# A change to a kernel

A Trainium2 kernel in raw Bass. Each change is traced through the code before it is run; then its result is given, and at the end why.

## The inputs

From the reference program:

~~~python
D_MODEL = 1024
BATCH = 1
SEQ = 512
DEPTH = 2
DEC_BATCH = 8
DEC_SEQ = 1
PAST_LEN = 512
PAGE_SIZE = 128
D_MIX = D_MODEL
ATTN_WIDTH = D_MIX // 2
CONV_CH = D_MIX - ATTN_WIDTH
HEAD_DIM = 64
N_HEADS = ATTN_WIDTH // (2 * HEAD_DIM)
N_SUB = 2 * N_HEADS
V_DIM = 2 * HEAD_DIM
ROT_DIM = HEAD_DIM // 4
ROPE_THETA = 500000.0
CONV_W = 31
CONV_BUF = CONV_W - 1
N_GROUPS = 4
EXP_PER_GROUP = 4
N_EXPERTS = N_GROUPS * EXP_PER_GROUP
TOP_K = 2
D_EXPERT = D_MODEL // 2
Q_BLOCK = 128
EPS = 1e-6
D_IN = 3 * ATTN_WIDTH + 2 * CONV_CH
kernel_name = 'hymba_diffattn_conformer_hiermoe_step'
_drawn_inputs = setup_inputs
def setup_inputs(seed: int = 0) -> dict:
    key = jax.random.key(seed)
    ks = jax.random.split(key, 32)
    f = jnp.float32
    n_pages = PAST_LEN // PAGE_SIZE
    n_phys = (DEC_BATCH * n_pages * 5) // 4
    nrm = lambda k, shape, s: jax.random.normal(k, shape, f) * s
    perm = jax.random.permutation(ks[5], n_phys)[:DEC_BATCH * n_pages]
    return {
        'x_prompt': nrm(ks[0], (BATCH, SEQ, D_MODEL), 1.0),
        'x_sample': nrm(ks[1], (DEC_BATCH, DEC_SEQ, D_MODEL), 1.0),
        'cache_k': nrm(ks[2], (DEPTH, n_phys, PAGE_SIZE, N_SUB, HEAD_DIM), 1.0),
        'cache_v': nrm(ks[3], (DEPTH, n_phys, PAGE_SIZE, N_HEADS, V_DIM), 1.0),
        'state_conv': nrm(ks[4], (DEPTH, DEC_BATCH, CONV_BUF, CONV_CH), 0.5),
        'page_table': perm.reshape(DEC_BATCH, n_pages).astype(jnp.int32),
        'norm1_g': 1.0 + nrm(ks[6], (DEPTH, D_MODEL), 0.02),
        'w_in': nrm(ks[7], (DEPTH, D_MODEL, D_IN), D_MODEL ** -0.5),
        'q_norm_g': 1.0 + nrm(ks[8], (DEPTH, HEAD_DIM), 0.02),
        'k_norm_g': 1.0 + nrm(ks[9], (DEPTH, HEAD_DIM), 0.02),
        'lam_q1': nrm(ks[10], (DEPTH, HEAD_DIM), 0.1),
        'lam_k1': nrm(ks[11], (DEPTH, HEAD_DIM), 0.1),
        'lam_q2': nrm(ks[12], (DEPTH, HEAD_DIM), 0.1),
        'lam_k2': nrm(ks[13], (DEPTH, HEAD_DIM), 0.1),
        'subln_g': 1.0 + nrm(ks[14], (DEPTH, V_DIM), 0.02),
        'conv_w': nrm(ks[15], (DEPTH, CONV_W, CONV_CH), CONV_W ** -0.5),
        'conv_b': nrm(ks[16], (DEPTH, CONV_CH), 0.02),
        'conv_ln_g': 1.0 + nrm(ks[17], (DEPTH, CONV_CH), 0.02),
        'conv_ln_b': nrm(ks[18], (DEPTH, CONV_CH), 0.02),
        'w_out': nrm(ks[19], (DEPTH, D_MIX, D_MODEL), D_MIX ** -0.5),
        'norm2_g': 1.0 + nrm(ks[20], (DEPTH, D_MODEL), 0.02),
        'w_router_group': nrm(ks[21], (DEPTH, D_MODEL, N_GROUPS), D_MODEL ** -0.5),
        'w_router_expert': nrm(ks[22], (DEPTH, D_MODEL, N_EXPERTS), D_MODEL ** -0.5),
        'w_gate': nrm(ks[23], (DEPTH, N_EXPERTS, D_MODEL, D_EXPERT), D_MODEL ** -0.5),
        'w_up': nrm(ks[24], (DEPTH, N_EXPERTS, D_MODEL, D_EXPERT), D_MODEL ** -0.5),
        'w_down': nrm(ks[25], (DEPTH, N_EXPERTS, D_EXPERT, D_MODEL), D_EXPERT ** -0.5),
    }
def setup_inputs(seed=0):
    import zlib
    import numpy as np
    out = dict(_drawn_inputs(seed))
    spreads = {}
    factors = {'subln_g': 15.433,
     'conv_ln_g': 7.567,
     'conv_ln_b': 16.23,
     'q_norm_g': 4.775,
     'lam_q1': 2.728,
     'lam_k1': 3.981,
     'norm2_g': 7.205}
    for name, (base, spread) in spreads.items():
        noise = np.random.default_rng([zlib.crc32(name.encode()), seed]).standard_normal(out[name].shape)
        drawn = base * np.exp(spread * noise) if base else spread * noise
        out[name] = __import__('jax').numpy.asarray(drawn.astype(out[name].dtype))
    for name, factor in factors.items():
        out[name] = (out[name] * factor).astype(out[name].dtype)
    return out
~~~

## The kernel

This version passes the check below. Parts that the changes do not touch are left out, as marked.

~~~python
import math
from contextlib import ExitStack
import numpy as np
import concourse.bass as bass
from concourse import mybir
ALU = mybir.AluOpType
ACT = mybir.ActivationFunctionType
AX = mybir.AxisListType.X
F32 = mybir.dt.float32
BF16 = mybir.dt.bfloat16
I32 = mybir.dt.int32
U32 = mybir.dt.uint32
P = 128
D = 1024
KC = D // P
SEQ, DEC = 512, 8
TOK = SEQ + DEC
TILES = SEQ // P + 1
SAMPLE = TILES - 1
DEPTH = 2
HEADS, SUBS, HD, VD = 4, 8, 64, 128
AW = 512
# ... lines 23 to 26 left out
BUF = TAPS - 1
TAPS_STEP = 15
PAIR_STEP = 10
CH = 4
# ... lines 31 to 38 left out
SLOTS = 6
# ... lines 40 to 77 left out
def const_layout():
    at, out = 0, {}
    for name, width in (("ident", P), ("before", P), ("ones", P), ("causal", P), ("iota", P),
# ... lines 81 to 84 left out
                        ("tile_pay", TILES * 3), ("eps", 1), ("tie", EXPERTS), ("rank_at", EXPERTS), ("shift", EXPERTS), ("upper", 1), ("lower_pad", 1),
# ... lines 86 to 89 left out
def const_table():
# ... lines 91 to 99 left out
    put("ones", np.ones((P, P)))
# ... lines 101 to 122 left out
    put("in_seq", np.kron(np.eye(4), np.ones((BUF, 1))))
    put("fold", np.tile(np.eye(32), (4, 1)))
    put("pad_row", TOK + p[:, None])
    valid = np.ones((P, TILES))
# ... lines 127 to 136 left out
    put("eps", np.full((P, 1), EPS))
# ... lines 138 to 149 left out
    put("lower_pad", np.where(p < HALF, TOK + p, 0)[:, None])
    put("shift", np.tile(shift, (P, 1)))
    return c
def hybrid_step(nc, a, o, x_rows, xn_rows):
# ... lines 154 to 166 left out
    with ExitStack() as ctx:
# ... lines 168 to 171 left out
        x = sb("x", [P, TILES, D])
        feat = sb("feat", [P, KC, TOK])
        ring = sb("ring", [P, SLOTS, KC * AW])
        w_last = sb("w_last", [P, KC * AW])
        v_rows = sb("v_rows", [P, TILES, AW])
        qk_t = sb("qk_t", [P, 2, HEADS, AW])
        u_t = sb("u_t", [P, CH, BUF + SEQ])
        conv = sb("conv", [P, CH, TOK])
        probs = sb("probs", [P, 4, AW])
        const = sb("const", [P, const_width])
        def cs(name, rows=P):
            at, width = where[name]
            return const[0:rows, at:at + width]
        ident = cs("ident")
        ones = cs("ones")
        pages = x[:, 0:4, :].rearrange("p t n -> p (t n)").rearrange("p (s n) -> p s n", n=AW)
# ... lines 188 to 194 stand in the diff
        state = qk_t[0:4 * BUF, :, :, :].rearrange("p a h n -> p (a h) n")[:, 2:4, :]
        state_w = v_rows[0:4 * BUF, 3, :]
        conv_w_rows = v_rows[0:TAPS, 1, :]
        u_last = qk_t[0:BUF, 0, 0, :]
        u_new = qk_t[0:DEC, 0, 1, :]
        qk_new = qk_t[0:DEC, 0, 2, :]
        o_rows = u_t[:, 0, BUF:]
        o_sq = u_t[:, 1, BUF:]
        probs_flat = probs[:, :, :].rearrange("p s n -> p (s n)")
        s_dec = u_t[0:DEC * SUBS, 3, 0:PAST + 1]
        rs_conv = ring[:, 0, 0:TOK]
        sq_conv = u_t[:, :, BUF:]
        qk_flat = qk_t[:, :, :, :].rearrange("p a h n -> p (a h n)")
        xe = qk_flat[:, 0:2 * D].rearrange("p (s n) -> p s n", s=2)
        ye = qk_flat[:, 2 * D:4 * D].rearrange("p (s n) -> p s n", s=2)
        xe_t = probs_flat.rearrange("p (s c n) -> p s c n", s=2, n=P)
# ... lines 211 to 223 left out
        conv_w = sb("conv_w", [P, CH, TAPS])
        w_route = sb("w_route", [P, KC, GROUPS + EXPERTS])
        u_smp = sb("u_smp", [P, CH, DEC])
# ... lines 227 to 234 left out
        rope = ring[:, 4, 6 * AW:7 * AW].rearrange("p (s n) -> p s n", s=4)
# ... lines 236 to 268 left out
        bank = [pair_bank[i // 2][:, i % 2, :] for i in range(4)]
# ... lines 270 to 276 left out
        slots = [ring[:, s, :] for s in range(SLOTS)]
        slots.append(w_last[:, :])
        slots.append(x[:, 0:4, :].rearrange("p t n -> p (t n)"))
        slots.append(feat[:, :, :].rearrange("p k n -> p (k n)")[:, 0:KC * AW])
# ... lines 281 to 284 left out
        k_used = sem("k_used")
# ... lines 286 to 316 left out
        qkt_ok = sem("qkt_ok")
        rep_ps = sem("rep_ps")
        rep_ok = sem("rep_ok")
        prod_read = sem("prod_read")
# ... lines 321 to 325 left out
        at_ok = sem("at_ok")
        pv_ps = sem("pv_ps")
# ... lines 328 to 345 left out
        xc_ok = sem("xc_ok")
        csq_ok = sem("csq_ok")
        var_ps = sem("var_ps")
        std_ok = sem("std_ok")
# ... lines 350 to 430 left out
        def _(sp):
# ... lines 432 to 445 left out
            def layer_weights(s, l):
                if s < 5:
                    unit(w_in[l:l + 1, :, :, s * AW:(s + 1) * AW], s, 0, l)
# ... lines 449 to 451 left out
            for l in range(DEPTH):
                sp.wait_ge(layer_go, l + 1)
                sp.sem_inc(tick, 1)
                from_prompt, from_sampled = (prompt, sampled) if l == 0 else (x_rows[0:SEQ, :], x_rows[SEQ:TOK, :])
# ... lines 456 to 474 left out
                with sp.Fori(1, 4) as g:
                    for half in range(2):
                        sp.wait_ge(k_used, l * 8 + g * 2 + (half - 1))
# ... lines 478 to 480 left out
                for half in range(2):
                    sp.wait_ge(k_used, l * 8 + 7 + half)
# ... lines 483 to 485 left out
                sp.wait_ge(prod_read, l * 8 + 10)
# ... lines 487 to 548 left out
            sp.dma_start(o["y_prompt"].rearrange("b s d -> (b s) d"), x_rows[0:SEQ, :]).then_inc(final_out, 16)
            sp.dma_start(o["y_sample"].rearrange("b s d -> (b s) d"), x_rows[SEQ:TOK, :]).then_inc(final_out, 16)
# ... lines 551 to 556 left out
        def _(pe):
# ... lines 558 to 563 left out
            with pe.Fori(0, DEPTH) as l:
# ... lines 565 to 567 left out
                for c in range(CH):
# ... lines 569 to 584 left out
                for c in range(CH):
                    if c >= 2:
                        pe.wait_ge(u_ok, l * CH + c - 1)
                    for half in range(2):
# ... lines 589 to 591 left out
                        for k in range(KC):
                            w = ring[:, 3 + half, k * AW + c * P:k * AW + (c + 1) * P]
                            pe.matmul(main[:, :], w, feat[:, k, 0:SEQ], start=(k == 0), stop=(k == KC - 1))
                            mm = pe.matmul(smp, w, feat[:, k, SEQ:TOK], start=(k == 0), stop=(k == KC - 1))
                        if c == CH - 1:
                            mm.then_inc(slot_used[3 + half], 1)
                    if c == CH - 1:
                        pe.matmul(bank[6][0:1, 0:1], ones[:, 0:1], ones[:, 0:1], start=True, stop=True)\
# ... lines 600 to 603 left out
                for c in range(CH):
                    for j in range(2):
                        mm = pe.matmul(bank[7][:, c * DEC + 4 * j:c * DEC + 4 * j + 4],
                                       state[:, j, c * P:(c + 1) * P], cs("in_seq", 4 * BUF), start=True, stop=True)
                mm.then_inc(st_ps, 1)
                def qkv(i, ks=range(KC)):
                    t = order[i]
                    if i < 2:
                        pe.wait_ge(u_ok, l * CH + 3 + i)
# ... lines 613 to 617 left out
                    for k in ks:
                        for j in range(3):
                            if i == 0 and k == 0:
                                pe.wait_ge(slot_in[j], l * 16 * loads_of(j) + 16)
                            mm = pe.matmul(dst[j][rows_at(t, j), :], feat[:, k, cols(t)],
                                           ring[:, j, k * AW:(k + 1) * AW], start=(k == 0), stop=(k == KC - 1))
# ... lines 624 to 627 left out
                    if i == TILES - 1:
                        pe.wait_ge(rep_ok, l * DEC + 6)
                        mm = pe.matmul(bank[7][0:1, 0:1], ones[:, 0:1], ones[:, 0:1], start=True, stop=True)
                    mm.then_inc(qkv_ps, 1)
                def turn_qk(i):
                    pe.wait_ge(qk_ok, l * TILES + i + 1)
                    if i >= 2:
                        pe.wait_ge(qkt_ok, l * SAMPLE + i - 1)
# ... lines 636 to 639 left out
                def spread(b):
# ... lines 641 to 643 left out
                    else:
                        pe.wait_ge(rep_ok, l * DEC + b)
                    pe.matmul(bank[7][:, :], ident[32:32 + DEC, 32 + b:33 + b].to_broadcast([DEC, P]), q_smp,
                              start=True, stop=True).then_inc(rep_ps, 1)
                def turn_u():
                    pe.wait_ge(u_ok, l * CH + 4)
                    for c in range(CH):
                        turn(bank[5][0:BUF, c * P:(c + 1) * P], u_t[:, c, SEQ:SEQ + BUF], P)
                    for c in range(CH):
                        mm = turn(bank[6][0:DEC, c * P:(c + 1) * P], u_smp[:, c, :], P)
                    mm.then_inc(ut_ps, 1)
                qkv(0)
                qkv(1)
                spread(0)
                turn_u()
                def means():
                    pe.wait_ge(conv_ok, l * 2 + 2)
                    pe.wait_ge(qk_free, l * TILES + TILES - 1)
                    for c in range(CH):
                        pe.matmul(bank[2][:, :], ones, conv[:, c, 0:SEQ], start=(c == 0), stop=(c == CH - 1))
# ... lines 664 to 676 stand in the diff
                    qkv(i, range(KC // 2, KC))
                    if i == 2:
                        pe.wait_ge(ut_ok, l + 1)
                    if i == TILES - 1:
# ... lines 681 to 693 stand in the diff
                    if n >= 2:
                        pe.wait_ge(exp_ok, l * 16 + n - 1)
                    width = (qt + 1) * P
                    for j in range(2):
                        pe.matmul(bank[2 * (n % 2) + j][:, 0:width], qk_t[64 * j:64 * j + 64, 0, h, cols(qt)],
                                  qk_t[64 * j:64 * j + 64, 1, h, 0:width], start=True, stop=False)
                    for j in range(2):
                        mm = pe.matmul(bank[2 * (n % 2) + j][:, qt * P:width], ident, cs("causal"), start=False, stop=True)
                    mm.then_inc(s_ps, 1)
                def turn_att(n):
                    qt, h = items[n]
                    pe.wait_ge(a_ok, l * 16 + n + 1)
                    if n >= 1:
                        pe.wait_ge(at_ok, l * 16 + n)
                    if n == 0:
                        pe.wait_ge(v_ok, l * TILES + TILES)
# ... lines 710 to 712 left out
                def values(n):
                    qt, h = items[n]
                    pe.wait_ge(at_ok, l * 16 + n + 1)
                    if h == 0 and qt >= 1:
                        pe.wait_ge(o_ok, l * 2 * SAMPLE + 2 * qt - 1)
                    for c in range(qt + 1):
                        mm = pe.matmul(bank[6][:, h * P:(h + 1) * P], att_t[:, n % 2, c * P:(c + 1) * P],
                                       v_rows[:, c, h * P:(h + 1) * P], start=(c == 0), stop=(c == qt))
                    mm.then_inc(pv_ps, 1)
                def turn_o(qt):
                    pe.wait_ge(o_ok, l * 2 * SAMPLE + 2 * qt + 2)
                    if qt >= 1:
                        pe.wait_ge(ot_ok, l * SAMPLE + qt)
                    else:
                        pe.wait_ge(dec_m, l + 1)
                    for h in range(HEADS):
                        mm = turn(bank[7][:, h * P:(h + 1) * P], o_rows[:, h * P:(h + 1) * P], P)
# ... lines 730 to 735 stand in the diff
                    pe.matmul(bank[7][0:DEC * SUBS, 0:1], sn_x[:, :], ones[0:DEC, 0:1], start=True, stop=True)\
                        .then_inc(dec_s, 1)
                def sampled_weights():
                    pe.wait_ge(dec_c, l + 1)
                    for g in range(PAGES):
                        pe.matmul(bank[5][:, g * 32:(g + 1) * 32], s_dec[:, g * P:(g + 1) * P], c_dec[:, 0:32],
                                  start=True, stop=True)
                    pe.matmul(bank[5][0:DEC, P:P + 32], c_dec[:, 32:40], c_dec[:, 0:32], start=True, stop=True)\
                        .then_inc(dec_a, 1)
                def sampled_new_values():
                    pe.wait_ge(dec_ok, l + 1)
                    pe.sem_inc(pe_tick, 1)
                    pe.matmul(bank[5][0:DEC * HEADS, :], a_new, v_rows[0:DEC, SAMPLE, :], start=True, stop=False)
                def sampled_values(b):
                    for j in range(PAGES):
                        slot = (b % 2) * PAGES + j
                        pe.wait_ge(page_in[slot], l * 128 + (b // 2) * 16 + 80)
# ... lines 753 to 764 stand in the diff
                    if n % 4 == 2 and n > 4:
                        turn_o(n // 4 - 1)
                    if n == 5:
                        sampled_scores()
                    if n == 7:
                        sampled_weights()
                    if n == 8:
                        sampled_new_values()
                    if n >= 8:
                        sampled_values(n - 8)
                values(15)
                pe.wait_ge(exp_ok, l * 16 + 16)
                pe.matmul(bank[2][0:1, 0:1], ones[:, 0:1], ones[:, 0:1], start=True, stop=True).then_inc(dec_o, 1)
                def sampled_turn():
                    pe.wait_ge(dec_w, l + 1)
                    pe.sem_inc(pe_tick, 1)
                    for h in range(HEADS):
                        mm = pe.matmul(bank[4][:, h * 32:(h + 1) * 32], o_wide[:, h * P:(h + 1) * P], cs("fold"),
                                       start=True, stop=True)
                    mm.then_inc(dec_t, 1)
                def sampled_norms():
                    pe.wait_ge(dec_q, l + 1)
                    pe.matmul(bank[5][:, 0:32], ones, o_dec[:, 1, :], start=True, stop=True).then_inc(dec_r, 1)
                def project(t, ks):
# ... lines 789 to 797 left out
                    for k in ks:
                        w = ring[:, 5, :] if k < 4 else w_last
# ... lines 800 to 802 left out
                        for j in range(2):
                            mm = pe.matmul(bank[2 * (t % 2) + j][rows_at(t, j), :], feat[:, k, cols(t)],
                                           w[:, (k % 4) * D + j * AW:(k % 4) * D + (j + 1) * AW],
# ... lines 806 to 841 left out
                pe.matmul(bank[7][:, 0:width + EXPERTS], cs("before"), chosen, start=True, stop=True)
                for later in range(1, TILES + 1):
                    mm = pe.matmul(bank[7][:, later * EXPERTS:width + EXPERTS], ones,
# ... lines 845 to 872 left out
                def gate_or_up(u, j, ks=range(KC)):
# ... lines 874 to 886 left out
                    if ks[-1] == KC - 1:
                        pe.matmul(bank[7][0:1, 0:1], ones[:, 0:1], ones[:, 0:1], start=True, stop=True)\
# ... lines 889 to 894 left out
                def down(u, ks=range(FC)):
# ... lines 896 to 912 left out
                    if ks[-1] == FC - 1:
                        pe.matmul(bank[2 + 2 * b][0:1, 0:1], ones[:, 0:1], ones[:, 0:1], start=True, stop=True)\
# ... lines 915 to 980 left out
        def _(act):
            def root(out, ssum, scale, rows=P):
                return act.activation(out, ssum, ACT.Sqrt, bias=cs("eps", rows), scale=scale)
# ... lines 984 to 989 left out
            with act.Fori(0, DEPTH) as l:
                at_l = bass.ds(l, 1)
                act.activation(small[:, 20:21], cs("eps"), ACT.Sqrt)
                def square(t):
                    act.wait_ge(x_in[t], l * 16 + 16)
                    act.activation(feat[:, 2 * t:2 * t + 2, 0:AW], x[:, t, :].rearrange("p (s n) -> p s n", s=2), ACT.Square,
# ... lines 996 to 1012 left out
                for c in range(CH):
                    act.wait_ge(u_ps, l * CH + c + 1)
                    if c >= 2:
                        act.wait_ge(u_ok, l * CH + c - 1)
# ... lines 1017 to 1047 left out
                def keys_out(i):
                    t = order[i]
                    n = rows_of[t]
                    act.wait_ge(qk_ok, l * TILES + i + 1)
                    dst = k_sample[at_l] if t == SAMPLE else k_prompt[at_l][:, t]
                    act.dma_start(dst.rearrange("a p n -> (a p) n"), qk_rows[0:n, i % 2, 1, :]).then_inc(k_out[i % 2], 16)
                    if i >= 1:
                        act.wait_ge(qkt_ps, l * SAMPLE + i)
                        if i == 1:
                            act.wait_ge(u_out, l * 48 + 48)
                        for j in range(2):
                            last = act.activation(qk_t[:, j, :, cols(t)],
                                                  bank[5 + j][:, :].rearrange("p (h n) -> p h n", h=HEADS), ACT.Copy)
                        last.then_inc(qkt_ok, 1)
                def replicate(b):
                    act.wait_ge(rep_ps, l * DEC + b + 1)
                    if b >= 2:
                        act.wait_ge(k_used, l * DEC + b - 1)
                    act.activation(q_rep[:, b % 2, :], bank[7][:, :], ACT.Copy).then_inc(rep_ok, 1)
                squares(0)
                keys_out(0)
                squares(1)
                replicate(0)
                rows_of_u()
                replicate(1)
                def squares_of_conv():
                    act.wait_ge(xc_ok, l + 1)
                    for c in range(CH):
                        act.activation(sq_conv[:, c, :], conv[:, c, 0:SEQ], ACT.Square)
# ... lines 1077 to 1094 stand in the diff
                    act.wait_ge(max_ok, l * 16 + n + 1)
                    if n >= 2:
                        act.wait_ge(at_ps, l * 16 + n - 1)
                    for j in range(2):
                        last = act.activation(probs[:, 2 * (n % 2) + j, 0:width], bank[2 * (n % 2) + j][:, 0:width],
                                              ACT.Exp, bias=mx[:, n % 2, j:j + 1],
                                              accum_out=zs[:, n % 2, j:j + 1])
                    last.then_inc(exp_ok, 1)
                def weights_out(n):
# ... lines 1104 to 1111 stand in the diff
                def heads_out(qt):
                    act.wait_ge(ot_ps, l * SAMPLE + qt + 1)
                    act.activation(feat[:, 0:HEADS, cols(qt)], bank[7][:, :].rearrange("p (h n) -> p h n", h=HEADS),
# ... lines 1115 to 1124 stand in the diff
                                       accum_out=small[0:DEC * SUBS, 10:11]).then_inc(dec_e, 1)
                    if n % 4 == 2 and n > 4:
                        heads_out(n // 4 - 1)
                act.wait_ge(dec_o, l + 1)
                act.wait_ge(cn_ok, l * 2 + 2)
                for c in range(CH):
                    last = act.activation(feat[:, 4 + c, :], conv[:, c, :], ACT.Silu, bias=vec[:, LB + c:LB + c + 1],
                                          scale=vec[:, LG + c:LG + c + 1])
                last.then_inc(cat_ok, 1)
                act.activation(o_wide, bank[5][:, :], ACT.Copy).then_inc(dec_w, 1)
                heads_out(SAMPLE - 1)
                for t in range(TILES):
                    n = rows_of[t]
                    if t >= 1:
                        act.drain()
                    act.wait_ge(x2_ok, l * TILES + t + 1)
# ... lines 1141 to 1158 left out
                def y_half(u):
# ... lines 1160 to 1163 left out
                    act.activation(ye[:, u % 2, 0:F], bank[0][:, :], ACT.Copy, scale=gate[:, u:u + 1])\
# ... lines 1165 to 1177 left out
                with act.If(n_spill > 0):
                    with act.Fori(0, n_spill) as i:
# ... lines 1180 to 1186 left out
                        act.activation(ye[:, 0, 0:F], bank[0][:, :], ACT.Copy, scale=gate[:, UNITS:UNITS + 1])\
                            .then_inc(sp_y, 1)
        @block.gpsimd
        def _(pool):
            pool.dma_start(x_rows[TOK:TOK + P, :], a["x_prompt"].rearrange("b s d -> (b s) d")[0:P, :])\
                .then_inc(y_add, 16)
            pool.wait_ge(start_in, 16)
            with pool.Fori(0, DEPTH) as l:
                with pool.Fori(0, 4) as g:
                    for half in range(2):
                        for j in range(4):
                            pool.wait_ge(page_in[half * 4 + j], l * 128 + g * 16 + 16)
                        pool.wait_ge(rep_ok, l * DEC + g * 2 + (half + 1))
                        pool.wait_ge(prod_read, l * DEC + g * 2 + (half + 1))
                        pool.tensor_tensor(
                            qk_prod[:, half, :, :], pages[:, half * 4:half * 4 + 4, :],
                            q_rep[:, half:half + 1, :].to_broadcast([P, PAGES, AW]), ALU.mult)\
                            .then_inc(k_used, 1)
# ... lines 1205 to 1207 left out
                def gather(e):
# ... lines 1209 to 1214 left out
                    pool.indirect_dma_start(out=xe[:, b, :], out_offset=None, in_=xn_rows[:, :],
                                            in_offset=bass.IndirectOffsetOnAxis(ap=rows_g[:, e:e + 1], axis=0),
                                            bounds_check=TOK - 1, oob_is_err=False).then_inc(xe_in[b], 16)
# ... lines 1218 to 1240 left out
                with pool.If(n_spill > 0):
                    with pool.Fori(0, n_spill) as i:
# ... lines 1243 to 1245 left out
                        pool.indirect_dma_start(
                            out=xe[:, 0, :], out_offset=None, in_=xn_rows[:, :],
                            in_offset=bass.IndirectOffsetOnAxis(ap=rows_g[:, UNITS:UNITS + 1], axis=0),
                            bounds_check=TOK - 1, oob_is_err=False).then_inc(sp_xe, 16)
# ... lines 1250 to 1258 left out
        def _(v):
            def tt(out, in0, in1, op):
                return v.tensor_tensor(out, in0, in1, op)
            def rsqrt(out, ssum, n, scale, rows=P):
                m, r, t = tmp[0:rows, 0:n], out, newton[0:rows, 0:n]
                v.tensor_scalar(m, ssum, scale, EPS, ALU.mult, ALU.add)
# ... lines 1265 to 1277 left out
            v.sem_inc(prod_read, 2)
# ... lines 1279 to 1282 left out
            with v.Fori(0, DEPTH) as l:
                def squares_sum(t):
# ... lines 1285 to 1287 left out
                    junk = feat[0:n, 6:8, 0:AW] if t == SAMPLE else feat[0:n, 2 * t:2 * t + 2, 0:AW]
                    v.tensor_tensor_reduce(out=junk, in0=src, in1=src, scale=1.0, scalar=0.0,
# ... lines 1290 to 1309 left out
                v.tensor_copy(conv_w[:, :, :], bank[1][:, 0:CH * TAPS].rearrange("p (c w) -> p c w", c=CH))\
# ... lines 1311 to 1322 left out
                v.tensor_tensor_reduce(out=qk_prod[:, 0, 0, 0:HD], in0=lam_vec[:, 0, :], in1=lam_vec[:, 1, :],
                                       scale=1.0, scalar=0.0, op0=ALU.mult, op1=ALU.add, accum_out=small[:, 0:1])
                v.tensor_tensor_reduce(out=qk_prod[:, 0, 1, 0:HD], in0=lam_vec[:, 2, :], in1=lam_vec[:, 3, :],
                                       scale=1.0, scalar=0.0, op0=ALU.mult, op1=ALU.add, accum_out=small[:, 1:2])
# ... lines 1327 to 1332 left out
                def glu(c):
                    v.wait_ge(sig_ok, l * CH + c + 1)
                    tt(u_t[:, c, BUF:], bank[2 * (c % 2)][:, :], sig_rows[:, c % 2, :], ALU.mult)
                    tt(u_smp[:, c, :], bank[4 + c % 2][:, 0:DEC], sig_smp[:, c % 2, :], ALU.mult).then_inc(u_ok, 1)
                def convolve(c, first=0, last=(TAPS - 1) // TAPS_STEP):
                    acc = conv[:, c, 0:SEQ]
                    v.drain()
                    if first == 0:
                        v.tensor_scalar(acc, u_t[:, c, 0:SEQ], conv_w[:, c, 0:1], vec[:, CB + c:CB + c + 1],
                                        ALU.mult, ALU.add)
                        v.drain()
                    with v.Fori(first, last) as g:
                        for i in range(TAPS_STEP):
                            w = g * TAPS_STEP + (i + 1)
                            v.scalar_tensor_tensor(acc, u_t[:, c, bass.ds(w, SEQ)], conv_w[:, c, bass.ds(w, 1)], acc,
                                                   ALU.mult, ALU.add)
                            v.drain()
                def convolve_two(c, first, last):
                    v.drain()
                    if first == 0:
                        for k in (c, c + 1):
                            v.tensor_scalar(conv[:, k, 0:SEQ], u_t[:, k, 0:SEQ], conv_w[:, k, 0:1],
                                            vec[:, CB + k:CB + k + 1], ALU.mult, ALU.add)
                        v.drain()
                    with v.Fori(first, last) as g:
                        for i in range(PAIR_STEP):
                            w = g * PAIR_STEP + (i + 1)
                            for k in (c, c + 1):
                                v.scalar_tensor_tensor(conv[:, k, 0:SEQ], u_t[:, k, bass.ds(w, SEQ)],
                                                       conv_w[:, k, bass.ds(w, 1)], conv[:, k, 0:SEQ], ALU.mult, ALU.add)
                            v.drain()
                def rows_norm(i):
                    t = order[i]
                    n = rows_of[t]
                    v.wait_ge(qsq_ok, l * TILES + i + 1)
                    v.reciprocal(rs[0:n, 0:16], rs[0:n, 0:16])
                    v.drain()
                    if i >= 2:
                        v.wait_ge(k_out[i % 2], 16 * K_OUTS[i % 2] * l + 16 * (i // 2))
                    if i >= 3:
                        v.wait_ge(qkt_ps, l * SAMPLE + i - 2)
                    for j in range(2):
                        last = tt(qk_rows[0:n, i % 2, j, :].rearrange("p (h d) -> p h d", d=HD),
                                  bank[2 * (i % 2) + j][rows_at(t, j), :].rearrange("p (h d) -> p h d", d=HD),
                                  rs[0:n, 8 * j:8 * j + 8].unsqueeze(2).to_broadcast([n, SUBS, HD]), ALU.mult)
                    last.then_inc(qk_free, 1)
                    v.drain()
                    for j in range(2):
                        q4 = qk_rows[0:n, i % 2, j, :].rearrange("p (h d) -> p h d", d=HD)
                        tt(q4, q4, head_rows[0:n, j:j + 1, :].to_broadcast([n, SUBS, HD]), ALU.mult)
                    v.drain()
                    both = qk_rows[0:n, i % 2, :, :].rearrange("p s (h d) -> p (s h) d", d=HD)
                    x1, x2 = both[:, :, 0:ROT], both[:, :, ROT:2 * ROT]
                    tab = [cs(name)[0:n, t * ROT:(t + 1) * ROT].unsqueeze(1).to_broadcast([n, 16, ROT])
                           for name in ("cos", "sin")]
                    r = [rope[0:n, j, :].rearrange("p (h d) -> p h d", d=ROT) for j in range(4)]
                    tt(r[0], x1, tab[0], ALU.mult)
                    tt(r[1], x2, tab[1], ALU.mult)
                    tt(r[2], x2, tab[0], ALU.mult)
                    tt(r[3], x1, tab[1], ALU.mult)
                    v.drain()
                    tt(x1, r[0], r[1], ALU.subtract)
                    tt(x2, r[2], r[3], ALU.add)
                    v.drain().then_inc(qk_ok, 1)
                def centre():
                    v.wait_ge(mean_ps, l + 1)
                    v.scalar_tensor_tensor(conv[:, :, 0:SEQ], bank[2][:, :].unsqueeze(1).to_broadcast([P, CH, SEQ]),
                                           -1.0 / AW, conv[:, :, 0:SEQ], ALU.mult, ALU.add)
                    v.scalar_tensor_tensor(conv[:, :, SEQ:TOK],
                                           bank[3][:, 0:DEC].unsqueeze(1).to_broadcast([P, CH, DEC]),
                                           -1.0 / AW, conv[:, :, SEQ:TOK], ALU.mult, ALU.add).then_inc(xc_ok, 1)
                def inverse_of_conv():
                    v.wait_ge(std_ok, l + 1)
                    v.reciprocal(rs_conv, rs_conv)
# ... lines 1407 to 1418 stand in the diff
                v.tensor_scalar(head_rows[:, 0, :], head_rows[:, 0, :], SCALE, None, ALU.mult)
                glu(0)
                convolve(0)
                glu(1)
                glu(2)
                convolve(1, 0, 1)
                glu(3)
                convolve(1, 1)
                v.drain()
                v.wait_ge(st_ps, l + 1)
                for c in range(CH):
                    y = conv[:, c, SEQ:TOK]
                    v.tensor_scalar(y, u_smp[:, c, :], conv_w[:, c, BUF:TAPS], vec[:, CB + c:CB + c + 1],
                                    ALU.mult, ALU.add)
                    v.drain()
                    last = tt(y, y, bank[7][:, c * DEC:(c + 1) * DEC], ALU.add)
                last.then_inc(conv_ok, 1)
                rows_norm(0)
                v.tensor_copy(q_smp, qk_rows[0:DEC, 0, 0, :]).then_inc(q_smp_ok, 1)
                tt(qk_new, qk_rows[0:DEC, 0, 0, :], qk_rows[0:DEC, 0, 1, :], ALU.mult)
                v.drain()
                v.tensor_reduce(sn[:, :], qk_new.rearrange("p (h d) -> p h d", d=HD), AX, ALU.add)
                v.drain()
                tt(sn_x[:, :].rearrange("p (b h) -> p b h", h=SUBS),
                   sn[:, :].unsqueeze(1).to_broadcast([DEC, DEC, SUBS]),
                   cs("own_seq", DEC).rearrange("p (b h) -> p b h", h=SUBS), ALU.mult)
                convolve_two(2, 0, 1)
                rows_norm(1)
                convolve_two(2, 1, 2)
                rows_norm(2)
                score_sums(0)
                score_sums(1)
                convolve_two(2, 2, 3)
# ... lines 1452 to 1463 stand in the diff
                    v.wait_ge(s_ps, l * 16 + n + 1)
                    if n >= 2:
                        v.wait_ge(exp_ok, l * 16 + n - 1)
                    v.tensor_reduce(mx[:, n % 2, :], pair_bank[n % 2][:, :, 0:width], AX, ALU.max, negate=True)\
                        .then_inc(max_ok, 1)
                def softmax_b(n):
                    qt, h = items[n]
                    width = (qt + 1) * P
                    v.wait_ge(exp_ok, l * 16 + n + 1)
                    v.reciprocal(rz[:, qt % 2, :, h], zs[:, n % 2, :])
                    v.drain()
                    v.tensor_scalar(tmp[:, 2:3], rz[:, qt % 2, 1, h:h + 1], zs[:, n % 2, 0:1], small[:, 4:5],
                                    ALU.mult, ALU.mult)
                    v.drain()
                    p0, p1 = probs[:, 2 * (n % 2), 0:width], probs[:, 2 * (n % 2) + 1, 0:width]
# ... lines 1479 to 1502 left out
                def sampled_combine():
                    v.wait_ge(dec_e, l + 1)
                    v.reciprocal(small[0:R, 11:12], small[0:R, 10:11])
                    v.tensor_scalar(small[0:R, 12:13], cs("odd", R), small[0:R, 4:5], cs("even", R), ALU.mult, ALU.add)
                    v.drain()
                    tt(small[0:R, 13:14], small[0:R, 12:13], small[0:R, 11:12], ALU.mult)
                    v.tensor_scalar(c_dec[:, 32:40], cs("row_seq", R), s_dec[:, PAST:PAST + 1], None, ALU.mult)
                    v.drain()
                    v.tensor_scalar(c_dec[:, 0:32], cs("pair", R), small[0:R, 13:14], None, ALU.mult).then_inc(dec_c, 1)
                def sampled_weights_out():
                    v.wait_ge(dec_a, l + 1)
                    for b in range(DEC):
                        own = slice(b * HEADS, (b + 1) * HEADS)
                        v.tensor_copy(a_wide[:, b, :, own], bank[5][:, 0:P].rearrange("p (g n) -> p g n", g=PAGES)[:, :, own])
                    v.tensor_copy(a_new[:, :], bank[5][0:DEC, P:P + 32]).then_inc(dec_ok, 1)
                    v.memset(u_t[:, 3, 0:BUF], 0.0)
                v.wait_ge(ut_ps, l + 1)
                softmax_a(0)
# ... lines 1521 to 1528 stand in the diff
                        score_sums(7)
                        v.drain().then_inc(dec_in, 1)
                    if n == 6:
                        sampled_max()
                    if n == 7:
# ... lines 1534 to 1539 stand in the diff
                        finish_rows(n // 4 - 1)
                finish_rows(SAMPLE - 1)
                v.wait_ge(dec_t, l + 1)
                for h in range(HEADS):
                    v.tensor_copy(o_dec[:, 0, h * DEC:(h + 1) * DEC], bank[4][:, h * 32 + h:(h + 1) * 32:HEADS])
                v.drain()
                tt(o_dec[:, 1, :], o_dec[:, 0, :], o_dec[:, 0, :], ALU.mult).then_inc(dec_q, 1)
                v.wait_ge(dec_r, l + 1)
                rsqrt(o_dec[:, 2, :], bank[5][:, 0:32], 32, 1.0 / VD)
                tt(o_dec[:, 0, :], o_dec[:, 0, :], o_dec[:, 2, :], ALU.mult)
                v.drain()
                v.tensor_scalar(feat[:, 0:HEADS, SEQ:TOK], o_dec[:, 0, :].rearrange("p (h b) -> p h b", h=HEADS),
                                vec[:, SUB + 1:SUB + 2], None, ALU.mult).then_inc(dec_f, 1)
                v.wait_ge(x_again, l * 32 + 32)
                def turned(t):
                    n = rows_of[t]
# ... lines 1556 to 1561 left out
                for t in range(TILES):
                    n = rows_of[t]
                    v.wait_ge(wo_ps, l * TILES + t + 1)
                    for j in range(2):
                        xs = x[0:n, t, j * AW:(j + 1) * AW]
# ... lines 1567 to 1574 left out
                    if t == 0:
# ... lines 1576 to 1578 left out
                        for j, c in ((0, 0), (1, 1), (9, 2)):
                            v.tensor_copy(pay[:, :, j], cs("tile_pay").rearrange("p (t c) -> p t c", c=3)[:, :, c])
# ... lines 1581 to 1590 left out
                index4 = cs("iota")[:, 0:GROUPS].unsqueeze(1).to_broadcast([P, TILES, GROUPS])
# ... lines 1592 to 1641 left out
                tt(t16[0], t16[0], cs("valid").unsqueeze(2).to_broadcast([P, TILES, EXPERTS]), ALU.mult)
# ... lines 1643 to 1654 left out
                iota = cs("iota").unsqueeze(1).to_broadcast([P, TILES, P])
                def early_rows():
# ... lines 1657 to 1667 left out
                    v.scalar_tensor_tensor(f[:, :, 0], f[:, :, 1], cs("pad_row"), f[:, :, 0], ALU.mult, ALU.add)
                    v.drain()
                    v.tensor_copy(rows_g[:, 0:FIXED], f[:, :, 0]).then_inc(idx_ok, 1)
                iota_e = cs("iota")[:, 0:EXPERTS]
# ... lines 1672 to 1677 left out
                v.scalar_tensor_tensor(ranks[:, 0, :], cnt[:, :], float(EXPERTS), cs("tie"), ALU.mult, ALU.add)
# ... lines 1679 to 1684 left out
                tt(place, across(1), cs("rank_at").unsqueeze(2).to_broadcast([P, EXPERTS, EXPERTS]), ALU.is_equal)
# ... lines 1686 to 1701 left out
                tt(key_s, key_s, cs("shift").unsqueeze(1).to_broadcast([P, TILES, EXPERTS]), ALU.add)
                v.drain()
                def slot_rows(src, row, g, f, at, known=0):
# ... lines 1705 to 1713 left out
                    v.scalar_tensor_tensor(f[:, :, 0], f[:, :, 1], cs("pad_row"), f[:, :, 0], ALU.mult, ALU.add)
# ... lines 1715 to 1730 left out
                for u in range(UNITS):
                    v.wait_ge(idx_ps, l * LISTS + u + 1)
                    for q, rows in zip(places_of(u), halves_of(u)):
                        wide = [P, TILES, rows.stop - rows.start]
                        last = tt(hot[:, u % 2, :, rows], cs("iota")[:, rows].unsqueeze(1).to_broadcast(wide),
                                  key_s[:, :, q:q + 1].to_broadcast(wide), ALU.is_equal)
                    last.then_inc(hot_ok, 1)
# ... lines 1738 to 1742 left out
                slot_rows(bank[0][:, 0:UNITS * PAY].rearrange("p (e c) -> p e c", c=PAY), rows_g[:, FIXED:UNITS],
                          gate[:, 0:UNITS], slot_f[:, :, :], cs("unit_pos"), FIXED)
                v.tensor_scalar(rows_g[:, UNITS + 1:], slot_f[:, :, 0],
                                cs("upper"), cs("lower_pad"), ALU.mult, ALU.add)
# ... lines 1747 to 1764 left out
                tt(flag.rearrange("p (e j) -> p e j", j=SPILL_J),
                   cnt[:, :].unsqueeze(2).to_broadcast([P, EXPERTS, SPILL_J]),
                   cs("spill_j").rearrange("p (e j) -> p e j", j=SPILL_J), ALU.is_gt)
                v.drain()
                v.tensor_tensor_scan(out=run, data0=ones[:, 0:n_pairs], data1=flag, initial=0.0, op0=ALU.mult, op1=ALU.add)
# ... lines 1770 to 1772 left out
                tt(spill_a, run.unsqueeze(1).to_broadcast([P, S, n_pairs]),
                   cs("spill_no").unsqueeze(2).to_broadcast([P, S, n_pairs]), ALU.is_equal)
# ... lines 1775 to 1778 left out
                for what, at in ((cs("expert_of"), 2), (cs("spill_j"), 10), (place_of[:, :], 20)):
# ... lines 1780 to 1822 left out
_OUTS = [("y_prompt", (1, SEQ, D)), ("y_sample", (DEC, 1, D)), ("k_prompt", (DEPTH, 1, SEQ, SUBS, HD)),
         ("v_prompt", (DEPTH, 1, SEQ, HEADS, VD)), ("conv_prompt", (DEPTH, 1, BUF, AW)),
         ("k_sample", (DEPTH, DEC, 1, SUBS, HD)), ("v_sample", (DEPTH, DEC, 1, HEADS, VD)),
         ("conv_sample", (DEPTH, DEC, BUF, AW))]
def kernel(**inputs):
# ... lines 1828 to 1844 left out
    x_rows = nc.dram_tensor("x_rows", (TOK + P, D), F32, kind="Internal").ap()
    xn_rows = nc.dram_tensor("xn_rows", (TOK, D), F32, kind="Internal").ap()
# ... lines 1847 to 1849 left out
~~~

## The check

Each version is built for the chip and then run in the instruction-level simulator with its race detector on. The run must end, and the outputs must be finite and agree with the reference within bounds. A version can fail by a data race, a semaphore race, a deadlock, NaN or inf, wrong values, a read of memory that it has not written, or a refusal by the build. The simulator fills memory that was never written with NaN and refuses most reads of bytes that still belong to an earlier tile. The race detector takes semaphore waits and drains, with what follows from them, as order. Queue order serves between TensorE's matmuls and transposes, except in the row-tile case below; on another engine it does not order a compute instruction's write after an earlier compute instruction's read, whatever the distance. It also counts as data races, when nothing orders them, two engines on one PSUM bank and 32-partition quadrant, reads included; two matmuls from different row tiles of one tiling mode into one bank and quadrant; and two Pool instructions in which different Q7 cores both read or both write the same 16 partitions, the cores being counted from each operand's start partition. A wait on an engine's compute instruction covers its earlier compute instructions. Most reads of SBUF or PSUM bytes last written under another tensor's name are refused, padding included.

## Change 1, to the kernel above

~~~diff
--- before.py
+++ after.py
@@ -188,7 +188,7 @@
         half4 = x[:, 4, :].rearrange("p (s n) -> p s n", n=AW)
         sig_rows = half4
         q_rep = half4
-        att_t = half4
+        att_t = ring[:, 4, 6 * AW:8 * AW].rearrange("p (s n) -> p s n", s=2)
         qk_prod = w_last[:, :].rearrange("p (s g n) -> p s g n", s=2, g=PAGES)
         qk_rows = ring[:, 4, 0:4 * AW].rearrange("p (b s n) -> p b s n", b=2, s=2)
         qk_sq = ring[:, 4, 4 * AW:6 * AW].rearrange("p (s n) -> p s n", s=2)
@@ -664,13 +664,17 @@
                     for c in range(CH):
                         mm = pe.matmul(bank[3][:, 0:DEC], ones, conv[:, c, SEQ:TOK], start=(c == 0), stop=(c == CH - 1))
                     mm.then_inc(mean_ps, 1)
-                def variances():
-                    pe.wait_ge(csq_ok, l + 1)
-                    for c in range(CH):
-                        pe.matmul(bank[2][:, :], ones, sq_conv[:, c, :], start=(c == 0), stop=(c == CH - 1))
-                    for c in range(CH):
-                        mm = pe.matmul(bank[3][:, 0:DEC], ones, u_smp[:, c, :], start=(c == 0), stop=(c == CH - 1))
-                    mm.then_inc(var_ps, 1)
+                def variance_of(c):
+                    if c == 0:
+                        pe.wait_ge(csq_ok, l + 1)
+                        pe.wait_ge(qkt_ok, l * SAMPLE + SAMPLE)
+                    pe.matmul(bank[5][:, :], ones, sq_conv[:, c, :], start=(c == 0), stop=(c == CH - 1))
+                    if c == CH - 1:
+                        pe.wait_ge(rep_ok, l * DEC + DEC)
+                        for k in range(CH):
+                            mm = pe.matmul(bank[7][:, 0:DEC], ones, u_smp[:, k, :],
+                                           start=(k == 0), stop=(k == CH - 1))
+                        mm.then_inc(var_ps, 1)
                 for i in range(2, TILES):
                     qkv(i, range(KC // 2))
                     spread(2 * i - 3)
@@ -681,13 +685,12 @@
                         means()
                     spread(2 * i - 2)
                     turn_qk(i - 1)
-                variances()
                 spread(7)
                 turn_qk(TILES - 1)
                 def scores(n):
                     qt, h = items[n]
                     if n == 1:
-                        pe.wait_ge(std_ok, l + 1)
+                        pe.wait_ge(xc_ok, l + 1)
                     if n == 0:
                         pe.wait_ge(qkt_ok, l * SAMPLE + SAMPLE)
                         pe.wait_ge(qk_free, l * TILES + TILES)
@@ -730,6 +733,7 @@
                     mm.then_inc(ot_ps, 1)
                 def sampled_scores():
                     pe.wait_ge(dec_in, l + 1)
+                    pe.wait_ge(std_ok, l + 1)
                     pe.sem_inc(pe_tick, 1)
                     for g in range(PAGES):
                         turn(bank[5][0:DEC * SUBS, g * P:(g + 1) * P], sc_dec[:, g, :], P)
@@ -753,12 +757,13 @@
                         mm = pe.matmul(bank[5][32 * j:32 * j + DEC * HEADS, :], a_wide[:, b, j, :], pages[:, slot, :],
                                        start=(b == 0 and j > 0), stop=(b == DEC - 1))
                     mm.then_inc(v_used, 1)
-                pe.wait_ge(rep_ok, l * DEC + DEC)
                 scores(0)
                 scores(1)
                 for n in range(16):
                     if n + 2 < 16:
                         scores(n + 2)
+                    if n < CH:
+                        variance_of(n)
                     turn_att(n)
                     if n >= 1:
                         values(n - 1)
@@ -1077,18 +1082,20 @@
                     act.activation(u_smp[:, :, :], conv[:, :, SEQ:TOK], ACT.Square).then_inc(csq_ok, 1)
                 for i in range(2, TILES):
                     squares(i)
-                    if i == TILES - 1:
-                        squares_of_conv()
-                    replicate(2 * i - 2)
-                    keys_out(i - 1)
-                    if i < 4:
+                    if i < TILES - 1:
+                        replicate(2 * i - 2)
+                        keys_out(i - 1)
                         replicate(2 * i - 1)
-                act.wait_ge(var_ps, l + 1)
-                act.activation(rs_conv[:, 0:SEQ], bank[2][:, :], ACT.Sqrt, bias=cs("eps"), scale=1.0 / AW)
-                act.activation(rs_conv[:, SEQ:TOK], bank[3][:, 0:DEC], ACT.Sqrt, bias=cs("eps"), scale=1.0 / AW)\
-                    .then_inc(std_ok, 1)
-                replicate(7)
+                    else:
+                        keys_out(i - 1)
+                        replicate(2 * i - 2)
                 keys_out(TILES - 1)
+                squares_of_conv()
+                def deviations():
+                    act.wait_ge(var_ps, l + 1)
+                    act.activation(rs_conv[:, 0:SEQ], bank[5][:, :], ACT.Sqrt, bias=cs("eps"), scale=1.0 / AW)
+                    act.activation(rs_conv[:, SEQ:TOK], bank[7][:, 0:DEC], ACT.Sqrt, bias=cs("eps"),
+                                   scale=1.0 / AW).then_inc(std_ok, 1)
                 def exps(n):
                     qt, h = items[n]
                     width = (qt + 1) * P
@@ -1104,8 +1111,6 @@
                     qt, h = items[n]
                     width = (qt + 1) * P
                     act.wait_ge(at_ps, l * 16 + n + 1)
-                    if n == 0:
-                        act.wait_ge(k_used, l * DEC + DEC)
                     if n >= 2:
                         act.wait_ge(pv_ps, l * 16 + n - 1)
                     act.activation(att_t[:, n % 2, 0:width], bank[4][:, 0:width], ACT.Copy).then_inc(at_ok, 1)
@@ -1115,10 +1120,13 @@
                                    ACT.Copy, scale=vec[:, SUB + 1:SUB + 2]).then_inc(ot_ok, 1)
                 exps(0)
                 exps(1)
+                replicate(7)
                 for n in range(16):
                     weights_out(n)
                     if n + 2 < 16:
                         exps(n + 2)
+                    if n == 4:
+                        deviations()
                     if n == 6:
                         act.wait_ge(dec_m, l + 1)
                         act.activation(s_dec, s_dec, ACT.Exp, bias=small[0:DEC * SUBS, 9:10],
@@ -1407,12 +1415,13 @@
                 def normalise(two):
                     part = conv[:, two:two + 2, :]
                     tt(part, part, rs_conv.unsqueeze(1).to_broadcast([P, 2, TOK]), ALU.mult).then_inc(cn_ok, 1)
-                def score_sums(b):
+                def score_sums(b, read=1):
                     v.wait_ge(k_used, l * DEC + b + 1)
                     for g in range(PAGES):
                         last = v.tensor_reduce(sc_dec[:, g, b * SUBS:(b + 1) * SUBS],
                                                qk_prod[:, b % 2, g, :].rearrange("p (h d) -> p h d", d=HD), AX, ALU.add)
-                    last.then_inc(prod_read, 1)
+                    if read:
+                        last.then_inc(prod_read, 1)
                 v.wait_ge(state_in, l * 16 * N_STATE_DMAS + 16 * N_STATE_DMAS)
                 tt(state[:, :, :], state[:, :, :], state_w.unsqueeze(1).to_broadcast([4 * BUF, 2, AW]), ALU.mult)\
                     .then_inc(st_ok, 1)
@@ -1452,12 +1461,11 @@
                 v.drain().then_inc(conv_ok, 1)
                 rows_norm(3)
                 score_sums(2)
-                score_sums(3)
+                score_sums(3, read=0)
+                rows_norm(4)
+                v.drain().then_inc(prod_read, 1)
                 centre()
-                rows_norm(4)
                 score_sums(4)
-                score_sums(5)
-                inverse_of_conv()
                 def softmax_a(n):
                     qt, h = items[n]
                     width = (qt + 1) * P
@@ -1521,8 +1529,12 @@
                 softmax_a(1)
                 for n in range(16):
                     softmax_b(n)
+                    if n == 4:
+                        v.wait_ge(var_ps, l + 1)
                     if n + 2 < 16:
                         softmax_a(n + 2)
+                    if n == 0:
+                        score_sums(5)
                     if n == 2:
                         score_sums(6)
                     if n == 3:
@@ -1534,6 +1546,8 @@
                         sampled_combine()
                     if n == 8:
                         sampled_weights_out()
+                    if n == 9:
+                        inverse_of_conv()
                     if n == 10 or n == 13:
                         normalise(0 if n == 10 else 2)
                     if n % 4 == 0 and n >= 4:
~~~

### Trace

1. Hunks in order.
- `att_t` moves from `half4` (`x[:, 4, :]`) to `ring[:, 4, 6*AW:8*AW]`.
- `variances` (banks 2, 3) becomes `variance_of(c)` (banks 5, 7; waits `csq_ok`, `qkt_ok`, `rep_ok`; increments `var_ps`).
- `scores(1)` waits `xc_ok` instead of `std_ok`.
- `sampled_scores` gains a `std_ok` wait.
- The `rep_ok` wait before `scores(0)` goes, and `variance_of(n)` runs at n = 0..3.
- ACT: replicates are reordered, `squares_of_conv` follows `keys_out(4)`, `deviations` runs at n = 4, and `replicate(7)` follows `exps(1)`.
- `weights_out` loses its `k_used` wait.
- Vector: `score_sums(3, read=0)`, then `rows_norm(4)`, then a drain that increments `prod_read`. `centre` comes later, `score_sums(5)` moves to n = 0, a `var_ps` wait appears at n = 4, and `inverse_of_conv` moves to n = 9.

2. `att_t` against `rope`. Both use `ring[:, 4, 6*AW:7*AW]`. The last rope access is in `rows_norm(4)` on Vector, before any `softmax_b`. The first `att_t` write, `weights_out(0)`, waits `at_ps`, and PE's `turn_att(0)` waits `a_ok`, which Vector gives later. That chain orders both the write-after-read and the write-after-write. The width is 2*AW as s=2, n=512, inside KC*AW. `qk_rows` (0:4*AW) and `qk_sq` (4:6*AW) are disjoint, so pending `k_out` DMAs do not touch it. The slot's weights were last read by PE's second gate matmuls, before all this in PE order. `att_t` reuse: write n waits `pv_ps` ≥ n-1, which is `values(n-2)`.

3. What next fills slot 4? `att_t` is read until `values(15)`. The SP lines that load slot 4 afterwards (487 to 548) are left out, as are the views in lines 211 to 233, so neither a too-early load nor another tenant of 7*AW:8*AW can be shown or excluded. This stays an open risk.

4. `half4` now holds `q_rep` only, after `sig_rows`. The removed `k_used` wait in `weights_out` protected `q_rep` from `att_t`. The areas no longer overlap, so that need is gone. The later reload of x follows unseen waits, but the last product leads through `k_used` 8, `score_sums(7)` and `dec_in` into PE at n = 5, well before the end of attention.

5. `prod_read` arithmetic. Start is 2. Product b waits b+1, so it needs b-1 increments. Per layer: sums 0, 1, 2, the drain, sums 4, 5, 6, 7, which is 8, matching SP's `l * 8 + 10`. Product 5 waits 6, four increments, now after `rows_norm(4)`. Half 1 was last read by `score_sums(3)`, and the drain covers it. Product 7 waits 8, six increments, met after `score_sums(5)` at n = 0.

6. Does the new order close a cycle?
- `replicate(5)` needs `k_used` 4; product 3 needs two increments, sums 0 and 1. That comes before `squares(4)`, and `qkv(4)` waits `rep_ok` 6, which is met.
- `rows_norm(4)` needs `squares(4)`, `qkt_ps` 2 and the earlier `k_out`; none needs `centre`.
- PE: `means` waits `conv_ok` 2 and `qk_free` 4 (`rows_norm(3)`), then `spread(6)` on `rep_ok` 6, then `turn_qk(3)`.
- ACT: `keys_out(3)` (`qkt_ps` 3), then `replicate(6)` with `k_used` 5: product 4 needs three increments, sums 0 to 2. `spread(7)` then passes `rep_ok` 7. `turn_qk(4)` needs `qkt_ok` 3, already given, and `keys_out(4)` follows.
- `squares_of_conv` needs `xc_ok`, from `centre` after `rows_norm(4)`. Nothing there waits on ACT work behind `squares_of_conv`.
- `replicate(7)` needs `rep_ps` 8 and `k_used` 6; product 5's increments came before `centre`. `exps(1)` ahead of it needs `softmax_a(1)`, before the loop. No cycle so far.

7. Loop trips. n = 0: `variance_of(0)` waits `csq_ok`, issued before `exps(0)`, so it is met. n = 3: `variance_of(3)` waits `rep_ok` 8, from `replicate(7)`, which precedes `weights_out(0)`. Vector at n = 4 waits `var_ps`, which PE gives after `scores(5)` (needs `exp_ok` 4, `exps(3)`); Vector has by then issued `softmax_a(5)`. ACT at n = 4: `weights_out(4)` needs `at_ps` 5, `exps(6)` needs `max_ok` 7, from Vector after the wait and PE's `scores(6)` at n = 4. Then `deviations` gives `std_ok`. PE's n = 5 `sampled_scores` waits it; none of its providers needs PE past n = 4. `dec_in` comes at n = 3, after `score_sums(7)`, whose product needs `rep_ok` 8. No deadlock.

8. PSUM. Banks 2 and 3: `centre` reads the means; `scores(1)` waits `xc_ok`, carried by the second of its instructions, which covers the first. Bank 5: `variance_of(0)` waits `qkt_ok` 4, ACT's read in `keys_out(4)`. Its reader is `deviations`, and the next writer is `sampled_scores` behind `std_ok`. Bank 7: the write waits `rep_ok` 8, so `replicate(7)` has read it. The next writers, the `dec_s` matmul and then `turn_o(0)` at n = 6, follow the `std_ok` wait in PE order. The groups are start/stop complete, in separate banks, with full 128-row operands; the half-row `scores` matmuls go to banks 0 to 3. The PSUM page says two engines on one bank and quadrant collide, reads included, and every pair above has a wait.

9. Longer life of the squares. `sq_conv` is `u_t[:, :, BUF:]`, shared with `o_rows`, `o_sq` and `s_dec`. PE reads it until n = 3. `finish_rows(0)`, whose body is left out, is called at n = 4, and `v.wait_ge(var_ps, l + 1)` precedes it. `sampled_max` is at n = 6. The `u_smp` squares are read before the `var_ps` increment too. Writing the squares over `u_t` follows `xc_ok`, after all taps on Vector, and ACT's `rows_of_u` is earlier.

10. `rs_conv` in slot 0. The q weights' reads by `qkv(4)` precede `var_ps` in PE order, so ACT's Sqrt write is ordered. `inverse_of_conv` at n = 9 waits `std_ok`. It ends with a reciprocal and no drain: does `normalise(0)` at n = 10 race with it? The VectorE page says a same-engine read-after-write needs an order. `softmax_b(10)` comes between, and it contains `v.drain()`. Closed. `conv` written by `normalise` was read by ACT's squares, which the `std_ok` chain covers, and ACT's Silu waits `cn_ok` 2.

11. `score_sums(4)` and (5) read halves 0 and 1 after `k_used` 5 and 6; their `sc_dec` writes finish before the drain with `dec_in`. Operands are legal: ACT reads fp32 PSUM and writes SBUF, and PE reads SBUF only.

12. Weighing. No printed line yields a race, a cycle or a wrong count. The riskiest new access is `att_t` in slot 4: its start is closed by the `at_ps` wait, while its end depends on an unseen SP gate. The second riskiest, the long-lived `sq_conv`, is closed by the `var_ps` wait at n = 4. The forecast is a pass; should it fail, a data race on slot 4 would be the likeliest form.

Verdict before the run: it passes the check (chance of passing: 73 in 100).

### Result

The version passed the check.

## Why change 1 passed

A near version failed with a data race:

~~~text
PsumBankConflict: PSUM bank conflict (core 0): Activation READ(bank4) and the earlier PE WRITE(bank4) both use PSUM bank 4, partitions 0-31, and nothing orders them: the earlier instruction is PE instruction #396 and engine Activation is only synchronized with PE instructions through #386.
Prior Instruction I-2772 :  PE Matmult out=[dt.float32@bank4_set+504:[[512, 128], [1, 8]]] in=[dt.float32@u_smp_set+24:[[32, 128], [1, 8]], dt.float32@const_set+256:[[1083, 128], [1, 128]]] start_tensor_calc=False stop_tensor_calc=True tile_size=(128, 128) tile_position=(0, 0)  update:S[var_ps]++1
[cut]
~~~

From that version to this one:

~~~diff
--- before.py
+++ after.py
@@ -671,6 +671,7 @@
                     pe.matmul(bank[5][:, :], ones, sq_conv[:, c, :], start=(c == 0), stop=(c == CH - 1))
                     if c == CH - 1:
+                        pe.wait_ge(rep_ok, l * DEC + DEC)
                         for k in range(CH):
-                            mm = pe.matmul(bank[4][:, SEQ - DEC:SEQ], ones, u_smp[:, k, :],
+                            mm = pe.matmul(bank[7][:, 0:DEC], ones, u_smp[:, k, :],
                                            start=(k == 0), stop=(k == CH - 1))
                         mm.then_inc(var_ps, 1)
@@ -734,5 +735,4 @@
                     pe.wait_ge(dec_in, l + 1)
                     pe.wait_ge(std_ok, l + 1)
-                    pe.wait_ge(rep_ok, l * DEC + DEC)
                     pe.sem_inc(pe_tick, 1)
                     for g in range(PAGES):
@@ -1095,5 +1095,5 @@
                     act.wait_ge(var_ps, l + 1)
                     act.activation(rs_conv[:, 0:SEQ], bank[5][:, :], ACT.Sqrt, bias=cs("eps"), scale=1.0 / AW)
-                    act.activation(rs_conv[:, SEQ:TOK], bank[4][:, SEQ - DEC:SEQ], ACT.Sqrt, bias=cs("eps"),
+                    act.activation(rs_conv[:, SEQ:TOK], bank[7][:, 0:DEC], ACT.Sqrt, bias=cs("eps"),
                                    scale=1.0 / AW).then_inc(std_ok, 1)
                 def exps(n):
~~~

The weakest place is the PSUM home of the sampled-token variance, written by PE inside the attention loop while ACT is busy reading other banks.

The near version wrote it to `bank[4][:, SEQ - DEC:SEQ]`, the bank that `weights_out` reads with `bank[4][:, 0:width]`. The message gives the write exactly: the last of the four matmuls, incrementing `var_ps`. The reader is likely `weights_out(2)`. Its `at_ps` wait covers PE through `turn_att(2)`. After that come one matmul of `values(1)`, four of `scores(5)`, one into bank 5 and four sampled ones: ten, the distance from #386 to #396. `scores(5)` waits only for `exps(3)`, which ACT issues before `weights_out(2)`. The columns are disjoint (0:128 against 504:512), but the check and the PSUM page both count bank and 32-partition quadrant.

This version writes `bank[7][:, 0:DEC]` after `pe.wait_ge(rep_ok, l * DEC + DEC)`. The last ACT read of bank 7 before it is `replicate(7)`, which that wait covers; `deviations` reads behind `var_ps`, and `sampled_scores` writes bank 7 only after its `std_ok` wait.

On a chip. No chip run of this version is shown, and a pass in the simulator leaves that open.

The trace in hindsight. Step 8 decided it: for banks 5 and 7 it names the last reader, the wait that covers it, and the next writer behind `std_ok`. Step 7 supports it by showing that `replicate(7)` precedes `weights_out(0)`, so the added `rep_ok` wait cannot block.

The recount agrees: `prod_read` starts at 2 and gains 8 per layer, matching SP's 10; product 5 needs four increments and product 7 six.

Step 3 rested on left-out SP loads and views. The pass settles its doubt about `att_t` in slot 4 for the simulator only. Step 9 placed `finish_rows(0)` by its call, since the body is left out; its `var_ps` wait at n = 4 stands in print.

To carry over. When an accumulation is moved into a loop where another engine reads PSUM, take its bank as a whole, not its columns, and check that a wait covers that bank's last reader before the first write and its new reader before the next write.
